# A change to a kernel

A Trainium2 kernel in raw Bass. Each change is traced through the code before it is run; then its result is given, and at the end why.

## The inputs

From the reference program:

~~~python
D_MODEL = 1024
BATCH = 1
SEQ = 256
DEPTH = 2
PLE_DIM = 256
N_EVEN = (DEPTH + 1) // 2
N_ODD = DEPTH // 2
DA_HEADS = 4
DA_HEAD_DIM = 64
DA_V_DIM = 2 * DA_HEAD_DIM
DA_QK_WIDTH = DA_HEADS * 2 * DA_HEAD_DIM
DA_WIDTH = DA_HEADS * DA_V_DIM
ROPE_THETA = 500000.0
ROT_DIM = DA_HEAD_DIM // 4
Q_BLOCK = 128
SC_WIDTH = 512
SC_WIDTH_CONV = 3
EVEN_IN_WIDTH = 3 * DA_QK_WIDTH // 2 * 2 // 2 * 0 + DA_QK_WIDTH * 2 + DA_WIDTH + 3 * SC_WIDTH
GM_WIDTH = D_MODEL
GM_GROUPS = 8
GM_GROUP_CH = GM_WIDTH // GM_GROUPS
GM_CHUNK = 128
D_FF = 2816
N_EXPERTS = 8
TOP_K = 2
MOE_BLOCK = 256
RMS_EPS = 1e-6
LN_EPS = 1e-5
HEAD_DIM = 64
D_MIX = D_MODEL
N_MIXERS = 4
N_GROUP_HEADS = D_MIX // (N_MIXERS * HEAD_DIM)
QB = 128
NEG = -1e30
TINY = 1e-30
BIG = 1e9
SWA_HEADS = N_GROUP_HEADS
SWA_KV_HEADS = 2
SWA_WINDOW = 128
MLA_HEADS = N_GROUP_HEADS
MLA_Q_RANK = 3 * D_MODEL // 16
MLA_KV_RANK = D_MODEL // 8
MLA_NOPE = 64
MLA_ROPE = 32
MLA_V = 64
ROPE_THETA_2 = 10000.0
NSA_CMP_LEN = 32
def setup_inputs(seed=0):
    out = dict(first_inputs(seed))
    for name, value in second_inputs(seed + 1).items():
        if name != "x":
            out[name + "_2"] = value
    return out
def setup_inputs(seed=0):
    import zlib
    import numpy as np
    out = dict(_drawn_inputs(seed))
    spreads = {}
    factors = {'ln_ple': 3.44,
     'c_ln_b': 4.944,
     'norm_mix_g_2': 8.0,
     'norm_mlp_g_2': 4.542,
     'b_ada_2': 2.674,
     'swa_sinks_2': 28.112,
     'mla_q_norm_g_2': 8.0,
     'mla_kv_norm_g_2': 8.0,
     'nsa_cmp_pos_k_2': 8.0,
     'nsa_cmp_pos_v_2': 31.15,
     'nsa_cmp_k_w1_2': 4.334,
     'nsa_cmp_k_w2_2': 4.198,
     'final_norm_g_2': 8.293}
    for name, (base, spread) in spreads.items():
        noise = np.random.default_rng([zlib.crc32(name.encode()), seed]).standard_normal(out[name].shape)
        drawn = base * np.exp(spread * noise) if base else spread * noise
        out[name] = jnp.asarray(drawn.astype(out[name].dtype))
    for name, factor in factors.items():
        out[name] = (out[name] * factor).astype(out[name].dtype)
    return out
~~~

## The kernel

This version passes the check below. Parts that the changes do not touch are left out, as marked.

~~~python
import math
from contextlib import ExitStack
import numpy as np
import concourse.bass as bass
from concourse import mybir
F32 = mybir.dt.float32
F32R = mybir.dt.float32r
I32 = mybir.dt.int32
U32 = mybir.dt.uint32
ALU = mybir.AluOpType
ACT = mybir.ActivationFunctionType
AX = mybir.AxisListType
P = 128
D = 1024
S = 256
KT = D // P
QB = S // P
BANK = 512
# ... lines 19 to 21 left out
PAIRS = 3
MOE_PAIRS = 4
F1 = 2816
NE = 8
# ... lines 26 to 52 left out
W_CIN = W_PLE0 + 5
W_COUT = W_CIN + 8
# ... lines 55 to 88 left out
def buffers_of_halves():
    moe = range(2 * W_MOE, 2 * W_PLE1)
    buffer = [(m - moe.start) % MOE_PAIRS if m in moe else m % PAIRS for m in range(2 * SLOTS)]
    held, before = {}, []
    for m, b in enumerate(buffer):
        before.append(held.get(b, -1))
        held[b] = m
    return buffer, before
# ... lines 97 to 117 left out
for _n, _w in [("gain", 80), ("subln", 1), ("conv", 12), ("invf", 1), ("bs", 8), ("router", 64),
               ("iota", 8), ("c", 8), ("bada", 64), ("mlag", 6), ("pos", 64), ("nsac", 2 * NCMP), ("ident", P),
               ("qscale", 6), ("cmpw2", 2 * 192), ("before", P), ("slot", 2 * P), ("rot0", P), ("rotm", P), ("cosm", S), ("sinm", S),
               ("alibi", 2 * S), ("causal", 2 * S), ("window", 2 * S), ("ple", 4 * S)]:
    COLS[_n] = (_at, _at + _w)
    _at += _w
# ... lines 124 to 130 stand in the diff
SCALED_AT = {k: 3 * i for i, k in enumerate(k for k in range(10) if k not in RAW)}
ROOTS_AT = {2: 5, 3: 7, 5: 12}
NORMS = ["mix0", "ffn0", "ple0", "mix1", "ffn1", "ple1", "b0mix", "b0mlp", "b1mix", "b1mlp"]
def attention_groups(block_layer):
    if block_layer is None:
# ... lines 136 to 149 left out
def build(nc, a, out):
    stream, consts, pos, c_in_row, lam_in, ln_rows, w_s, sinks, bada_rows, fin_row, x_in = (
        a[n] for n in ("stream", "consts", "pos", "c", "lam", "ln_rows", "w_s", "sinks", "bada_rows", "fin_row", "x"))
    with ExitStack() as ctx:
        def sb(name, shape, dt=F32):
            return ctx.enter_context(nc.sbuf_tensor(name, shape, dt))
        def sem(name):
            return ctx.enter_context(nc.semaphore(name))
        ps = ctx.enter_context(nc.psum_tensor("ps", [P, 8, BANK], F32))
        ring = sb("ring", [P, RING, SLOT])
        w_hi = sb("w_hi", [P, PAIRS, HALF], F32R)
        w_lo = sb("w_lo", [P, PAIRS, HALF], F32R)
        x_hi = sb("x_hi", [P, KT, S], F32R)
        x_lo = sb("x_lo", [P, KT, S], F32R)
        h_hi = sb("h_hi", [P, 2, BANK], F32R)
        h_lo = sb("h_lo", [P, 2, BANK], F32R)
        resid = sb("resid", [P, QB, D])
        xT = sb("xT", [P, KT, S])
# ... lines 168 to 172 left out
        ones = sb("ones", [P, P])
        stat = sb("stat", [P, 16])
# ... lines 175 to 189 left out
        top = sb("top", [P, QB, 8])
        topi = sb("topi", [P, QB, 8], U32)
        route = sb("route", [P, QB, 4, 8])
        logit = sb("logit", [P, QB, 8])
        member = sb("member", [P, QB, NE])
        place = sb("place", [P, QB, NE + 1])
# ... lines 196 to 200 left out
        most = sb("most", [P, 8])
# ... lines 202 to 206 left out
        def col(name, a=0, n=None):
            lo, hi = COLS[name]
            return con[:, lo + a:(lo + a + n if n is not None else hi)]
        ident = col("ident")
# ... lines 211 to 216 left out
        v_rows = arena[:, 2048:4096].rearrange("p (b n) -> p b n", b=QB)
# ... lines 218 to 249 left out
        y_hi = nc.alloc_sbuf_tensor_at("y_hi", [P, D], F32R, offset=top_at)
        y_lo = nc.alloc_sbuf_tensor_at("y_lo", [P, D], F32R, offset=top_at + 4 * D)
        y_slots = nc.alloc_sbuf_tensor_at("y_slots", [P, D], F32, offset=top_at)
        x_store = nc.dram_tensor("x_store", (NE * P, D), F32, kind="Internal").ap()
        y_store = nc.dram_tensor("y_store", ((NE - 1) * P, D), F32, kind="Internal").ap()
        pickT = h_hi[:, 0, 256:512]
        probT = nc.alloc_sbuf_tensor_at("probT", [P, 2, 8, P], F32, offset=top_at)
        scratch = xT[:, :, :].rearrange("p k s -> p (k s)")
        blk = scratch[:, 1024:1536].rearrange("p (v l n) -> p v l n", v=2, n=16)
        def half_buffer(m):
            b = BUFFER[m]
            return (w_hi[:, b, :], w_lo[:, b, :]) if b < PAIRS else (w_hi3[:, :], w_lo3[:, :])
# ... lines 262 to 276 left out
        consts_made = sem("consts_made")
        root_asked = sem("root_asked")
        root_ready = sem("root_ready")
        rows_scaled = sem("rows_scaled")
        rowsT_ready = sem("rowsT_ready")
# ... lines 282 to 287 stand in the diff
        out_ready = sem("out_ready")
        squared = sem("squared")
        normed = sem("normed")
        projT_kept = sem("projT_kept")
        vrows_kept = sem("vrows_kept")
# ... lines 293 to 318 left out
        resid_ready = sem("resid_ready")
# ... lines 320 to 328 left out
        logits_ready = sem("logits_ready")
        route_asked = sem("route_asked")
        route_exp = sem("route_exp")
# ... lines 332 to 400 left out
        def bc(ap, n):
            return ap.unsqueeze(2).broadcast_to([ap.shape[0], ap.shape[1], n])
# ... lines 403 to 406 left out
        def _(sp):
            sp.dma_start(resid[:, :, :], x_in.rearrange("(b p) n -> p b n", p=P)).then_inc(resid_in, 16)
# ... lines 409 to 429 left out
        def _(pe):
# ... lines 431 to 437 left out
            unsplit = [None]
            def keep_warm(n, b):
                for _ in range(n):
                    pe.matmul(ps[:, b, :], x_hi[:, 6, 0:P], x_lo[:, 4:6, :].rearrange("p a s -> p (a s)"),
                              start=True, stop=True)
            def rowsT(k):
                def turn(t, f):
                    at = ps[:, 4 + f // 2, (f % 2) * S + t * P:(f % 2) * S + (t + 1) * P]
                    c = slice(f * P, (f + 1) * P)
                    return pe.transpose(at, (resid if k == 6 or k in RAW else rows)[:, t, c], ident)
                def scaled(n):
                    if k in RAW:
# ... lines 450 to 456 stand in the diff
                    turn(0, f)
                scaled(2)
                for f in range(KT):
                    if f == 4:
                        if k in RAW:
                            scaled(3)
                        for late in range(4, KT):
                            turn(0, late)
                        if k not in RAW:
                            scaled(3)
# ... lines 467 to 474 stand in the diff
                    if k == KT - 1:
                        unsplit[0] = None
            def feature_tile(m, b, i):
                w = half_slot(m, KT)
                for k in range(KT):
                    x_tile(k)
                    last = product(ps[:, b, i * S:(i + 1) * S], [v[:, k, :] for v in w],
                                   (x_hi[:, k, :], x_lo[:, k, :]), k == 0, k == KT - 1)
# ... lines 483 to 496 left out
            def row_part(w, t, lhs, b0, start, stop):
                for h in range(2):
                    row_end[0] = product(ps[:, b0 + 2 * t + h, :], [v[:, t * P:(t + 1) * P] for v in lhs],
                                            [v[:, 0, h * BANK:(h + 1) * BANK] for v in w], start, stop)
# ... lines 501 to 717 left out
            def gated_transposes(t):
                pe.wait_ge(gated, t + 1)
                for half in range(2):
                    for i in range(4):
                        f = 4 * half + i
                        last = pe.transpose(ps[:, 2 * t + half, i * P:(i + 1) * P], rows[:, t, f * P:(f + 1) * P], ident)
                    last.then_inc(catT_ready, 1)
            u0, c0 = 2 * (W_CIN + 4), 2 * W_COUT
# ... lines 726 to 729 left out
            for t in range(QB):
                for k in range(5, KT):
                    if t == 0:
                        w.append(half_slot(u0 + k, 1))
                    if (t, k) == (1, KT - 1):
                        gated_transposes(0)
                    row_part(w[k - 5], t, (x_hi[:, k, :], x_lo[:, k, :]), 4, False, k == KT - 1)
# ... lines 737 to 749 left out
                    if (t, k) == (0, 2):
                        gated_transposes(1)
                    row_part(w[k], t, (x_hi[:, k, :], x_lo[:, k, :]), 4, k == 0, False)
                    if t == 1:
                        row_end[0].then_inc(half_done, 1)
# ... lines 755 to 775 stand in the diff
                for half_ in range(2):
                    for i in range(4):
                        f = 4 * half_ + i
                        for t in range(QB):
                            last = pe.matmul(ps[:, 6 + half_, i * P:(i + 1) * P], rows[:, t, f * P:(f + 1) * P],
                                             sel[:, t, :], start=t == 0, stop=t == 1)
                    last.then_inc(w.gather_ready, 1)
            def turn_slots(e):
                pe.wait_ge(x_slots_in, 16 * e)
                for half_ in range(2):
                    for i in range(4):
                        f = 4 * half_ + i
                        last = pe.transpose(ps[:, 6 + half_, i * P:(i + 1) * P], x_slots[:, f * P:(f + 1) * P], ident)
                    last.then_inc(moe.gather_ready, 1)
            def moe_up(m, k0, s, c0):
                w = half_slot(m, 2)
                for i in range(2):
                    k = k0 + i
                    last = product(ps[:, s % 2, :], [v[:, k, c0:c0 + P] for v in (x_hi, x_lo)],
                                   [v[:, i, :] for v in w], k == 0, k == KT - 1)
                last.then_inc(half_done, 1)
            def moe_turn(s):
                pe.wait_ge(moe.hid_ready, s + 1)
                for i in range(2):
                    c = 256 * (s % 2) + i * P
                    last = pe.transpose(ps[:, 2, c:c + P], hid_rows[:, s % 2, i * P:(i + 1) * P], ident)
# ... lines 802 to 1107 left out
        def _(dve):
            steps = [0]
            def link(ins):
                steps[0] += 1
                ins.then_inc(dve_step, 1)
                dve.wait_ge(dve_step, steps[0])
# ... lines 1114 to 1136 left out
            def split_to(m_end):
                for m in range(split_at[0], min(m_end, split_end[0])):
                    if m % 2 == 0:
                        for slot in ada_before(m // 2):
                            fold(slot)
                    dve.wait_ge(hi_ready, m + 1)
                    a = m % 2 * HALF
                    hi, lo = half_buffer(m)
                    q = PLACE["work", m // 2]
                    dve.tensor_tensor(lo, ring[:, q % RING, a:a + HALF], hi.bitcast(F32), ALU.subtract)\
                        .then_inc(lo_ready, 1)
                    split_at[0] = m + 1
# ... lines 1149 to 1155 left out
            def root(src, n, scale, eps):
                dve.tensor_scalar(stat[:, 0:n], src, scale, eps, ALU.mult, ALU.add).then_inc(root_asked, 1)
                roots[0] += 1
                dve.wait_ge(root_ready, roots[0])
# ... lines 1160 to 1162 left out
            def ask_root(k, t):
                if k == 6:
                    sum_of_squares(6, 2 * t + 2)
                    m, q = stat[:, 2 * t:2 * t + 1], stat[:, 2 * t + 1:2 * t + 2]
                    dve.tensor_scalar(m, stat[:, 8 + 2 * t:9 + 2 * t], 1.0 / D, RMS_EPS, ALU.mult, ALU.add)
                    link(dve.tensor_scalar(q, stat[:, 9 + 2 * t:10 + 2 * t], 1.0 / D, None, ALU.mult))
                    ins = dve.scalar_tensor_tensor(out=q, in0=m, scalar=RMS_EPS, in1=q, op0=ALU.mult, op1=ALU.add)
                elif t == 0:
                    if SQUARES[k] == 2:
                        link(dve.tensor_tensor_reduce(out=rows[:, 0, :], in0=resid[:, 0, :], in1=resid[:, 0, :],
                                                      scale=1.0, scalar=0.0, op0=ALU.mult, op1=ALU.add,
                                                      accum_out=stat[:, 8:9]))
                    else:
                        sum_of_squares(k, 1)
                    ins = dve.tensor_scalar(stat[:, 0:1], stat[:, 8:9], 1.0 / D, RMS_EPS, ALU.mult, ALU.add)
                else:
                    sum_of_squares(k, SQUARES[k] - 1)
                    link(dve.tensor_scalar(stat[:, 1:2], stat[:, 9:10], 1.0 / D, RMS_EPS, ALU.mult, ALU.add))
                    sum_of_squares(k, SQUARES[k])
                    ins = dve.scalar_tensor_tensor(out=stat[:, 1:2], in0=stat[:, 10:11], scalar=1.0 / D,
                                                   in1=stat[:, 1:2], op0=ALU.mult, op1=ALU.add)
                ins.then_inc(root_asked, 1)
                roots[0] += 1
                asked[t] = roots[0]
            asked = [0, 0]
            def scale(k, t):
                dve.wait_ge(root_ready, asked[t])
                if k == 10:
                    dve.scalar_tensor_tensor(out=rows[:, t, :], in0=resid[:, t, :], scalar=stat[:, t:t + 1],
                                             in1=ln_g, op0=ALU.mult, op1=ALU.mult).then_inc(out_ready, 1)
                else:
                    r = stat[:, 2 * t + 1:2 * t + 2] if k == 6 else stat[:, t:t + 1]
                    src, dst = (rows, resid) if k == 6 else (resid, rows)
                    if k == 4:
                        dve.wait_ge(moe_gain_in, 16)
                        for c in (slice(0, BANK), slice(BANK, D)):
                            ins = dve.scalar_tensor_tensor(out=rows[:, t, c], in0=resid[:, t, c], scalar=r,
                                                           in1=moe_gain[:, c], op0=ALU.mult, op1=ALU.mult)
                            if (t, c.start) != (0, 0):
                                ins.then_inc(rows_scaled, 1)
                        return
                    for c in [slice(0, D)] if t == 0 else [slice(0, BANK), slice(BANK, D)]:
                        dve.tensor_scalar(dst[:, t, c], src[:, t, c], r, None, ALU.mult).then_inc(rows_scaled, 1)
            def norm(k, gain, shift=None, next_half=None, before=None, between=None, early=False):
                if not early and k not in RAW:
                    ask_root(k, 1)
                if before is not None:
                    before()
                if next_half is not None:
                    split_to(next_half)
                if k not in RAW:
                    scale(k, 1)
                if next_half is not None:
# ... lines 1216 to 1227 stand in the diff
                                      shift[:, f:f + 1], ALU.mult, ALU.add).then_inc(gained, 1)
                turns = {0: (0, 1), 2: (4,), 3: (5,)} if shift is not None else {}
                for f in range(KT):
                    for ahead_ in turns.get(f, ()):
                        modulate(ahead_)
                    dve.wait_ge(normed_hi, KT * NORM_AT[k] + (f + 1 if shift is not None else f // 2 * 2 + 2))
                    hi = x_hi[:, f, :].bitcast(F32)
                    if shift is not None:
                        if f in OWN_TILES:
                            dve.wait_ge(gained, GAINED_AT[k] + OWN_TILES.index(f) + 1)
                        else:
                            dve.wait_ge(modulated, 4 * (k - 6) + ACT_TILES.index(f) + 1)
                        ins = dve.tensor_tensor(x_lo[:, f, :], xT[:, f, :], hi, ALU.subtract)
                    else:
                        ins = dve.scalar_tensor_tensor(out=x_lo[:, f, :], in0=ps[:, 4 + f // 2, (f % 2) * S:(f % 2 + 1) * S],
                                                       scalar=gain[:, f:f + 1], in1=hi, op0=ALU.mult, op1=ALU.subtract)
                    ins.then_inc(normed, 1)
            def gain(k):
                return col("gain", 8 * k, 8)
            branches = [0]
            def add_branch(k, end, gate=None, first_half=0, b0=4):
                split_to(2 * end)
                branches[0] += 1
                for t in range(QB):
# ... lines 1252 to 1256 left out
                    if gate is not None:
                        link(dve.tensor_tensor(rows[:, t, :], src, gate, ALU.mult))
                        src = rows[:, t, :]
                    soon = gate is None or first_half
                    if t == 0:
# ... lines 1262 to 1275 stand in the diff
                ask_root(k, 1)
            def attention_parts(layer):
                groups = attention_groups(layer)
                base = GROUP_BASE[0 if layer is None else layer + 1]
                def soften(i):
# ... lines 1281 to 1293 left out
                    if kind in ("diff", "mla"):
                        table = col("causal", qb * S, kw)
                    else:
                        table = {"swa": col("window", qb * S, kw), "nsac": col("nsac", qb * NCMP, NCMP)}\
                            .get(kind, col("alibi", qb * S, kw))
                    for u in range(4):
                        o = head_of(kind, u)
                        slope = SLOPES[{"swa": 0, "moba": 2}.get(kind, 1) + 3 * o]
                        scale = {"mla": 96.0 ** -0.5, "diff": 0.125}.get(kind, slope)
# ... lines 1303 to 1375 left out
            def keep_gated(t):
                for half in range(2):
                    dve.wait_ge(catT_hi, 2 + 2 * t + half + 1)
                    at = slice(None), slice(4 * half, 4 * half + 4), slice(t * P, (t + 1) * P)
                    dve.tensor_tensor(x_lo[at], ps[:, 2 * t + half, :].rearrange("p (f s) -> p f s", f=4),
                                      x_hi[at].bitcast(F32), ALU.subtract).then_inc(catT_kept, 1)
            def keep_cat(count, before, gain=None):
                for n in range(count):
                    dve.wait_ge(catT_hi, before + n + 1)
# ... lines 1385 to 1394 left out
            def first_heads(before):
                for t in range(QB):
                    dve.wait_ge(catT_hi, before + t + 1)
                    hi, lo = (v.rearrange("p (a b) s -> p a b s", b=2)[:, 0:4:3, :, t * P:(t + 1) * P]
                              for v in (x_hi, x_lo))
                    dve.tensor_tensor(lo, ps[:, t, :].rearrange("p (a b s) -> p a b s", a=2, b=2), hi.bitcast(F32),
                                      ALU.subtract).then_inc(catT_kept, 1)
            def two_heads(f0, b, before):
                dve.wait_ge(catT_hi, before + 1)
                hi, lo = (v[:, f0:f0 + 2, :].rearrange("p f (t s) -> p t f s", t=2) for v in (x_hi, x_lo))
                dve.tensor_tensor(lo, ps[:, b, :].rearrange("p (t f s) -> p t f s", t=2, f=2), hi.bitcast(F32),
                                  ALU.subtract).then_inc(catT_kept, 1)
# ... lines 1407 to 1411 left out
            def scale_columns(l, i):
                dve.wait_ge(ada_taken, 2 * l + i + 1)
                dve.scalar_tensor_tensor(out=modg[:, i, :], in0=ada[:, 16 * i + 8:16 * i + 16], scalar=1.0,
                                         in1=gain(6 + 2 * l + i), op0=ALU.add, op1=ALU.mult).then_inc(modg_ready, 1)
                dve.wait_ge(modg_ready, 2 * l + i + 1)
            dve.memset(ones[:, :], 1.0).then_inc(consts_made, 1)
# ... lines 1418 to 1515 left out
            dve.tensor_scalar(stat[:, 0:8], stat[:, 8:16], 1.0 / P, RMS_EPS, ALU.mult, ALU.add).then_inc(root_asked, 1)
            roots[0] += 1
            split_to(reach(2 * (W_BCH + 4) + 1))
            dve.wait_ge(root_ready, roots[0])
# ... lines 1520 to 1538 left out
            def split_ple(layer):
                split(h_hi[:, 0, :], h_lo[:, 0, :], col("ple", 2 * S * layer, 2 * S)).then_inc(ple_split, 1)
# ... lines 1541 to 1544 left out
            def ple(layer, k, last=None):
# ... lines 1546 to 1548 left out
                for t in range(QB):
# ... lines 1550 to 1553 left out
                    for half in range(2):
# ... lines 1555 to 1558 left out
                        ins.then_inc(resid_ready, 1)
                        if last is not None and half == 1:
                            dve.wait_ge(resid_ready, 4 * (k - 1) + 2 * t + 2)
# ... lines 1562 to 1576 left out
            for t in range(QB):
                dve.wait_ge(gelu_done, 2 * t + 2)
                for half in range(2):
                    ins = dve.bn_stats(bn[:, t, half, :], v_rows[:, t, half * BANK:(half + 1) * BANK])
                link(ins)
                link(dve.bn_aggr(mv[:, t, :], bn[:, t].rearrange("p a b -> p (a b)")))
                link(dve.tensor_copy(stat[:, 8 + t:9 + t], mv[:, t, 1:2]))
            dve.tensor_scalar(stat[:, 4:6], stat[:, 8:10], 1.0, LN_EPS, ALU.mult, ALU.add).then_inc(root_asked, 1)
            roots[0] += 1
            split_to(reach(u0 + 1))
            dve.wait_ge(root_ready, roots[0])
            dve.wait_ge(ln_in, 16 * 3)
            for t in range(QB):
                split_to(reach(u0 + 2 * t + 1))
                link(dve.tensor_scalar(v_rows[:, t, :], v_rows[:, t, :], mv[:, t, 0:1], stat[:, 4 + t:5 + t],
                                       ALU.subtract, ALU.mult))
                link(dve.tensor_tensor(v_rows[:, t, :], v_rows[:, t, :], ln_g, ALU.mult))
                split_to(reach(u0 + 2 * t + 2))
                dve.tensor_tensor(v_rows[:, t, :], v_rows[:, t, :], ln_b, ALU.add).then_inc(vn_ready, 1)
            split_to(reach(u0 + 5))
            for t in range(QB):
                for half in range(2):
                    dve.wait_ge(gelu_done, 4 + 2 * t + half + 1)
                    dve.wait_ge(spatial_ready, 2 * t + half + 1)
                    for i in range(4):
                        g = 4 * half + i
                        ins = dve.scalar_tensor_tensor(out=rows[:, t, g * P:(g + 1) * P],
                                                       in0=ps[:, 2 * t + half, i * P:(i + 1) * P],
                                                       scalar=col("bs", g, 1), in1=u_rows[:, t, g * P:(g + 1) * P],
                                                       op0=ALU.add, op1=ALU.mult)
                ins.then_inc(gated, 1)
                split_to(reach(u0 + 6 + 2 * t))
# ... lines 1609 to 1626 stand in the diff
            link(dve.reciprocal(prob[3], prob[2]))
            dve.tensor_tensor(prob[4], prob[1], prob[3], ALU.mult)
            for t in range(QB):
                for n in range(2):
                    ins = dve.tensor_scalar(route[:, t, 2 + n, :], col("iota"), route[:, t, 0, n:n + 1],
                                            None, ALU.is_equal)
            link(ins)
            link(dve.tensor_tensor(member[:, :, :], route[:, :, 2, :], route[:, :, 3, :], ALU.add))
            for t in range(QB):
                for n in range(2):
                    dve.tensor_copy(chosen[:, t, n, :], route[:, t, 2 + n, :])
                    ins = dve.tensor_scalar(route[:, t, 2 + n, :], route[:, t, 2 + n, :], route[:, t, 1, 3 + n:4 + n],
                                            None, ALU.mult)
# ... lines 1640 to 1651 stand in the diff
            dve.wait_ge(routed, 1)
            def select(w, n):
                rank = col("slot", w.chunk * P, P)
                e = slice(n, n + 1) if isinstance(n, int) else bass.ds(n, 1)
                for t in range(QB):
                    pl = place[:, t, e]
# ... lines 1658 to 1661 left out
            def take(w, counts, c0=0):
                for h in range(2):
                    dve.wait_ge(w.gathered_hi, counts[h])
                    f = slice(4 * h, 4 * h + 4)
                    dve.tensor_tensor(x_lo[:, f, c0:c0 + P], ps[:, 6 + h, :].rearrange("p (f c) -> p f c", f=4), x_hi[:, f, c0:c0 + P].bitcast(F32),
                                      ALU.subtract).then_inc(w.gathered_lo, 1)
            def find_spots():
                over, at = spots[:, 0], spots[:, 1]
                dve.tensor_scalar(over, place[:, :, 0:NE], float(P), float(1 << 16), ALU.is_ge, ALU.mult)
                link(dve.scalar_tensor_tensor(out=at, in0=rep(col("iota"), QB), scalar=float(P), in1=place[:, :, 0:NE],
# ... lines 1672 to 1676 left out
                link(dve.tensor_reduce(spot.rearrange("p b c -> p (b c)"), chosen.rearrange("p b c e -> p (b c) e"),
                                       AX.X, ALU.add))
                dve.tensor_copy(spot_i[:, :, :], spot[:, :, :]).then_inc(spots_ready, 1)
            def merge_picked(t, n):
# ... lines 1681 to 1684 left out
                dve.scalar_tensor_tensor(out=resid[:, t, :], in0=picked[:, t, n, :], scalar=route[:, t, 1, 3 + n:4 + n],
                                         in1=resid[:, t, :], op0=ALU.mult, op1=ALU.add).then_inc(tokens_merged, 1)
            def moe_lo(s):
                dve.wait_ge(moe.hidT_hi, s + 1)
                c = 256 * (s % 2)
                dve.tensor_tensor(h_lo[:, s % 2, 0:256], ps[:, 2, c:c + 256], h_hi[:, s % 2, 0:256].bitcast(F32),
                                  ALU.subtract).then_inc(moe.hidT_lo, 1)
# ... lines 1692 to 1724 left out
            def more_experts(w):
                select(w, 0)
                take(w, [1, 2])
                dve.memset(most[:, 2:3], 0.0).then_inc(w.merged, 1)
# ... lines 1729 to 1732 left out
            def expert(w, turn, x, at):
                def e(per, plus):
                    return turn * (2 * per) + (x * per + plus)
                def ahead(halves):
                    for m in range(at[0], min(x * EH + halves + PAIRS, BODY)):
                        dve.wait_ge(w.hi_ready, turn * BODY + (2 * w.first + m + 1))
                        a = m % 2 * HALF
                        dve.tensor_tensor(w_lo[:, m % PAIRS, :], ring[:, m // 2 % RING, a:a + HALF],
                                          w_hi[:, m % PAIRS, :].bitcast(F32), ALU.subtract).then_inc(w.lo_ready, 1)
                        at[0] = m + 1
                def lo(j):
                    dve.wait_ge(w.hidT_hi, e(J1, j + 1))
                    c = 256 * (j % 2)
                    dve.tensor_tensor(h_lo[:, j % 2, 0:256], ps[:, 2, c:c + 256], h_hi[:, j % 2, 0:256].bitcast(F32),
                                      ALU.subtract).then_inc(w.hidT_lo, 1)
# ... lines 1748 to 1775 left out
            def gain_finals(t):
                dve.wait_ge(fin_in, 16)
                dve.tensor_tensor(rows[:, t, :], resid[:, t, :], ln_g, ALU.mult).then_inc(finals_gained, 1)
# ... lines 1779 to 1785 left out
            with dve.If(fitting(dve)):
                split_y(NE - 1)
                split_to(2 * W_PLE1 + 1)
                for t in range(QB):
                    moe_merge(NE - 1, t).then_inc(resid_ready, 2)
# ... lines 1791 to 1794 left out
            with dve.Else():
# ... lines 1796 to 1801 left out
                dve.memset(most[:, 1:2], 0.0).then_inc(resid_ready, 4)
# ... lines 1803 to 1912 left out
        def _(act):
            steps = [0]
            def link(ins):
                steps[0] += 1
                ins.then_inc(act_step, 1)
                act.wait_ge(act_step, steps[0])
            split_at, split_end = [0], [2 * W_PLE1]
            def split_to(m_end):
                for m in range(split_at[0], min(m_end, split_end[0])):
                    q, a = PLACE["work", m // 2], m % 2 * HALF
                    act.wait_ge(landed[q % RING], 16 * (q // RING + 1))
                    if BEFORE[m] >= 0:
                        act.wait_ge(half_done, BEFORE[m] + 1)
                    act.activation(half_buffer(m)[0], ring[:, q % RING, a:a + HALF], ACT.Copy).then_inc(hi_ready, 1)
                    split_at[0] = m + 1
# ... lines 1928 to 1930 left out
            def square(src, junk, n):
                act.activation(junk, src, ACT.Square, accum_out=stat[:, n:n + 1]).then_inc(squared, 1)
            def roots_of(k):
                act.wait_ge(root_ready, ROOTS_AT[k] + 2)
            def square_rows(k, splits=None):
                added = 4 * (k - 1)
                halves = [slice(h * BANK, (h + 1) * BANK) for h in range(2)]
                if k == 6:
                    for t in range(QB):
                        act.wait_ge(resid_ready, added + 2 * t + 2)
                        square(resid[:, t, :], scratch[:, t * D:(t + 1) * D], 8 + 2 * t)
                        act.wait_ge(finals_gained, t + 1)
                        act.wait_ge(squared, sum(SQUARES[:k]) + 2 * t + 1)
                        square(rows[:, t, :], scratch[:, t * D:(t + 1) * D], 9 + 2 * t)
                        if t == 0:
                            split_to(splits)
                    return
                if SQUARES[k] == 3:
                    act.wait_ge(resid_ready, added + 2)
                    square(resid[:, 0, :], scratch[:, 0:D], 8)
                if splits is not None:
                    split_to(splits)
                for h in range(2):
                    if k:
                        act.wait_ge(resid_ready, added + 3 + h)
                    square(resid[:, 1, halves[h]], scratch[:, D + h * BANK:D + (h + 1) * BANK], 9 + h)
            def norm_hi(k, splits=None, between=None):
# ... lines 1958 to 1963 left out
                def tile_(f):
                    act.wait_ge(rowsT_ready, 4 * k + f // 2 + 1)
# ... lines 1966 to 1973 left out
                for f in range(KT):
                    if k < 6:
                        ins = act.activation(x_hi[:, f, :], tile_(f), ACT.Copy, scale=col("gain", 8 * k + f, 1))
                    else:
                        if f in turns:
                            modulate(turns[f])
                        if f in OWN_TILES:
                            act.wait_ge(gained, GAINED_AT[k] + OWN_TILES.index(f) + 1)
# ... lines 1982 to 1994 left out
            act.activation(csilu[:, :], col("c"), ACT.Silu).then_inc(csilu_ready, 1)
            def keep_tiles(dst, count, n0, first=0):
                for s in range(first, count):
                    slots_done(n0 + s + 1)
                    act.activation(dst[:, 2 * s:2 * s + 2, :].rearrange("p a s -> p (a s)"),
                                   ps[:, s % 4, :], ACT.Copy).then_inc(projT_kept, 1)
# ... lines 2001 to 2016 left out
            def attention_parts(layer):
# ... lines 2018 to 2030 left out
                def keep(i):
# ... lines 2032 to 2038 left out
                    act.activation(probT[0:kp, g % 2, 0:4 * nkb, :].rearrange("p a b -> p (a b)"),
                                   bank(4, 2)[0:kp, 0:4 * nkb * P], ACT.Copy).then_inc(probT_kept, 1)
                return exps, keep
            def keep_heads(gain):
                for t in range(QB):
                    act.wait_ge(catT_ready, t + 1)
                    act.activation(h_hi[:, :, :].rearrange("p a (b s) -> p (a b) s", b=2)[:, :, t * P:(t + 1) * P],
                                   ps[:, 4 + 2 * t, :].rearrange("p (f s) -> p f s", f=4),
                                   ACT.Copy, scale=gain).then_inc(catT_hi, 1)
            def keep_cat(count, before, gain=None):
                for n in range(count):
                    act.wait_ge(catT_ready, before + n + 1)
                    t, half = (n, 0) if count == 2 else (n // 2, n % 2)
                    act.activation(x_hi[:, 4 * half:4 * half + 4, t * P:(t + 1) * P],
                                   ps[:, 4 + 2 * t + half, :].rearrange("p (f s) -> p f s", f=4),
                                   ACT.Copy, scale=1.0 if gain is None else gain).then_inc(catT_hi, 1)
            def first_heads(before):
                for t in range(QB):
                    act.wait_ge(catT_ready, before + t + 1)
# ... lines 2058 to 2060 left out
            def two_heads(f0, b, before):
                act.wait_ge(catT_ready, before + 1)
                act.activation(x_hi[:, f0:f0 + 2, :].rearrange("p f (t s) -> p t f s", t=2),
                               ps[:, b, :].rearrange("p (t f s) -> p t f s", t=2, f=2), ACT.Copy).then_inc(catT_hi, 1)
# ... lines 2065 to 2075 left out
            act.activation(lam[:, 2:4], lam[:, 0:2], ACT.Exp).then_inc(lam_exp, 1)
            slots_done(W_V + 2)
            act.activation(v1.rearrange("p b n -> p (b n)"), bank(0, 2), ACT.Copy).then_inc(vrows_kept, 1)
# ... lines 2079 to 2110 left out
            def ple(layer):
                slots_done((W_PLE0, W_PLE1)[layer] + 4)
                roots_of((2, 5)[layer])
                for b in range(4):
                    act.activation(rows[:, b // 2, (b % 2) * BANK:(b % 2 + 1) * BANK], ps[:, b, :], ACT.Sigmoid,
                                   scale=stat[:, b // 2:b // 2 + 1]).then_inc(ple_gated, 1)
# ... lines 2117 to 2125 left out
            norm_hi(3, 2 * W_CIN + PAIRS)
# ... lines 2127 to 2130 left out
            act.dma_start(x_store.rearrange("(e p) n -> p e n", p=P),
                          x_slots.unsqueeze(1).broadcast_to([P, NE, D])).then_inc(store_cleared, 16)
            def gelu(dst, b0, t):
                for half in range(2):
                    act.activation(dst[:, t, half * BANK:(half + 1) * BANK], ps[:, b0 + 2 * t + half, :], ACT.Gelu,
                                   scale=stat[:, t:t + 1]).then_inc(gelu_done, 1)
            def keep_gated(t):
                for half in range(2):
                    act.wait_ge(catT_ready, 2 + 2 * t + half + 1)
                    act.activation(x_hi[:, 4 * half:4 * half + 4, t * P:(t + 1) * P],
                                   ps[:, 2 * t + half, :].rearrange("p (f s) -> p f s", f=4), ACT.Copy).then_inc(catT_hi, 1)
# ... lines 2142 to 2145 left out
            gelu(v_rows, 0, 0)
            split_to(reach(u0))
            gelu(v_rows, 0, 1)
# ... lines 2149 to 2151 left out
            split_to(reach(u0 + 7))
            keep_gated(0)
            act.wait_ge(half_done, u0 + KT)
            gelu(u_rows, 4, 1)
            split_to(reach(u0 + KT))
# ... lines 2157 to 2167 stand in the diff
                    f = slice(4 * h, 4 * h + 4)
                    act.activation(x_hi[:, f, c0:c0 + P], ps[:, 6 + h, :].rearrange("p (f c) -> p f c", f=4), ACT.Copy)\
                        .then_inc(w.gathered_hi, 1)
            def moe_hi(s):
                act.wait_ge(moe.hidT_ready, s + 1)
                c = 256 * (s % 2)
                act.activation(h_hi[:, s % 2, 0:256], ps[:, 2, c:c + 256], ACT.Copy).then_inc(moe.hidT_hi, 1)
            def keep_y(e):
# ... lines 2176 to 2179 left out
                for h in range(2):
                    act.activation(to[:, h * BANK:(h + 1) * BANK], ps[:, 4 + h, :], ACT.Copy).then_inc(moe.y_kept, 1)
            def moe_step(s):
# ... lines 2183 to 2191 left out
                if e == NE - 1 and j == 5:
                    act.wait_ge(moe.selT_ready, 1)
                    act.activation(pickT, ps[:, 3, 0:256], ACT.Copy).then_inc(moe.selT_kept, 1)
# ... lines 2195 to 2202 left out
            def expert(w, turn, x, at):
                def e(per, plus):
                    return turn * (2 * per) + (x * per + plus)
                def ahead(halves):
                    for m in range(at[0], min(x * EH + halves + PAIRS, BODY)):
# ... lines 2208 to 2210 left out
                        if m >= PAIRS:
                            act.wait_ge(w.done, turn * BODY + (2 * w.first + m + 1 - PAIRS))
# ... lines 2213 to 2219 left out
                def hi(j):
                    act.wait_ge(w.hidT_ready, e(J1, j + 1))
                    c = 256 * (j % 2)
                    act.activation(h_hi[:, j % 2, 0:256], ps[:, 2, c:c + 256], ACT.Copy).then_inc(w.hidT_hi, 1)
# ... lines 2224 to 2265 left out
            for l in range(2):
# ... lines 2267 to 2276 left out
                act.activation(v2.rearrange("p b n -> p (b n)"), bank(4, 2), ACT.Copy).then_inc(vrows_kept, 1)
# ... lines 2278 to 2284 left out
                def keep_queries():
                    act.wait_ge(half_done, h0 + 2 * B_SMALL + 1)
                    act.activation(qm.rearrange("p h s -> p (h s)"), bank(2, 2), ACT.Copy).then_inc(mlaheads_kept, 1)
# ... lines 2288 to 2291 left out
                def keep_values():
                    act.wait_ge(half_done, h0 + 2 * B_SMALL + 2)
                    act.activation(vm.rearrange("p b n -> p (b n)"), bank(2), ACT.Copy).then_inc(mlaheads_kept, 1)
# ... lines 2295 to 2298 left out
                def keep_columns():
                    act.wait_ge(cmpT_ready, l + 1)
                    act.activation(hidc[:, :, 0:NCMP], ps[:, 7, 0:32].rearrange("p (v n) -> p v n", v=2)[:, :, 0:NCMP],
                                   ACT.Copy).then_inc(cmpact_ready, 1)
                def keep_blocks():
                    act.wait_ge(cmp_ready, l + 1)
                    link(act.activation(kcmp[:, 0:NCMP], ps[:, 7, 32:32 + NCMP], ACT.Copy))
                    act.activation(vcmp[0:NCMP, :], ps[0:NCMP, 7, 64:128], ACT.Copy).then_inc(cmp_kept, 1)
# ... lines 2307 to 2353 left out
        def _(pool):
# ... lines 2355 to 2357 left out
            def root(at, w):
                pool.wait_ge(root_asked, roots[0] + 1)
                pool.tensor_tensor(stat[:, at:at + w], stat[:, at:at + w], neghalf[:, 0:w], ALU.pow)\
                    .then_inc(root_ready, 1)
# ... lines 2362 to 2512 left out
    half = 8
# ... lines 2514 to 2519 left out
    con["router"] = row_tiles(np.asarray(i["router_w"])[0], KT)
# ... lines 2521 to 2597 left out
~~~

## The check

Each version is built for the chip and then run in the instruction-level simulator with its race detector on. The run must end, and the outputs must be finite and agree with the reference within bounds. A version can fail by a data race, a semaphore race, a deadlock, NaN or inf, wrong values, a read of memory that it has not written, or a refusal by the build. The simulator fills memory that was never written with NaN and refuses most reads of bytes that still belong to an earlier tile.

## Change 1, to the kernel above

~~~diff
--- before.py
+++ after.py
@@ -124,7 +124,7 @@
 NCOLS = _at
 FIRST_COLS = COLS["cmpw2"][0]
 NORM_AT = {k: i for i, k in enumerate((0, 1, 2, 3, 5, 6, 7, 8, 9))}
-GAINED_AT = {4: 0, 6: 4, 7: 8, 8: 12, 9: 16}
+GAINED_AT = {6: 0, 7: 4, 8: 8, 9: 12}
 OWN_TILES, ACT_TILES = (0, 1, 4, 5), (2, 3, 6, 7)
 SQUARES = (2, 3, 3, 3, 3, 3, 4, 3, 3, 3, 3)
 RAW = (2, 3, 5)
@@ -282,6 +282,7 @@
         gained = sem("gained")
         normed_hi = sem("normed_hi")
         first_rows = sem("first_rows")
+        router_rows = sem("router_rows")
         finals_gained = sem("finals_gained")
         modg_ready = sem("modg_ready")
         modulated = sem("modulated")
@@ -450,7 +451,7 @@
                         pe.wait_ge(resid_ready, 4 * (k - 1) + 1 + n)
                     else:
                         pe.wait_ge(rows_scaled, SCALED_AT[k] + n)
-                if k in (1, 4, 6, 7, 9):
+                if k in (1, 6, 7, 9):
                     keep_warm(18, 6 if k in (7, 9) else 2)
                 scaled(1)
                 for f in range(4):
@@ -467,8 +468,7 @@
                     last = turn(1, f)
                     if f % 2:
                         last.then_inc(rowsT_ready, 1)
-                if k != 4:
-                    unsplit[0] = KT * NORM_AT[k]
+                unsplit[0] = KT * NORM_AT[k]
             def x_tile(k):
                 if unsplit[0] is not None:
                     pe.wait_ge(normed, unsplit[0] + k + 1)
@@ -755,21 +755,27 @@
             for k in (3, 4):
                 row_tile(c0 + k, (x_hi[:, k, :], x_lo[:, k, :]), 4, False, False)
             last_rows(c0 + 5, [(x_hi[:, k, :], x_lo[:, k, :]) for k in range(5, KT)], 4, False)
-            rowsT(4)
-            keep_warm(4, 2)
-            pe.wait_ge(gained, GAINED_AT[4] + 4)
+            for t in range(QB):
+                for half in range(2):
+                    pe.wait_ge(resid_ready, 4 * 3 + (2, 3 + half)[t])
+                    for i in range(4):
+                        f = 4 * half + i
+                        last = pe.transpose(ps[:, 2 * t + half, i * P:(i + 1) * P], resid[:, t, f * P:(f + 1) * P], ident)
+                    last.then_inc(rowsT_ready, 1)
             for t in range(QB):
                 for k in range(KT):
-                    last = pe.matmul(ps[:, 0, t * 8:(t + 1) * 8], xT[:, k, t * P:(t + 1) * P],
+                    if k % 4 == 0:
+                        pe.wait_ge(router_rows, 2 * t + k // 4 + 1)
+                    last = pe.matmul(ps[:, 4, t * 8:(t + 1) * 8], xT[:, k, t * P:(t + 1) * P],
                                      col("router", k * 8, 8), start=k == 0, stop=k == KT - 1)
-            last.then_inc(logits_ready, 1)
+                last.then_inc(logits_ready, 1)
             keep_warm(18, 2)
             pe.wait_ge(member_ready, 1)
-            pe.matmul(ps[:, 1, 0:8], col("before"), member[:, 0, :], start=True, stop=True)
-            pe.matmul(ps[:, 1, 8:16], col("before"), member[:, 1, :], start=True, stop=False)
-            pe.matmul(ps[:, 1, 8:16], ones[:, :], member[:, 0, :], start=False, stop=True)
+            pe.matmul(ps[:, 5, 0:8], col("before"), member[:, 0, :], start=True, stop=True)
+            pe.matmul(ps[:, 5, 8:16], col("before"), member[:, 1, :], start=True, stop=False)
+            pe.matmul(ps[:, 5, 8:16], ones[:, :], member[:, 0, :], start=False, stop=True)
             for t in range(QB):
-                last = pe.matmul(ps[:, 1, 16:24], ones[:, :], member[:, t, :], start=t == 0, stop=t == 1)
+                last = pe.matmul(ps[:, 5, 16:24], ones[:, :], member[:, t, :], start=t == 0, stop=t == 1)
             last.then_inc(ranks_ready, 1)
             def gather(w, ready):
                 pe.wait_ge(w.sel_ready, ready)
@@ -1216,12 +1222,6 @@
                     split_to(next_half + 1)
                 if between is not None:
                     between()
-                if k == 4:
-                    for b in range(4):
-                        dve.wait_ge(rowsT_ready, 4 * k + b + 1)
-                        dve.tensor_copy(xT[:, 2 * b:2 * b + 2, :].rearrange("p f s -> p (f s)"), ps[:, 4 + b, :])\
-                            .then_inc(gained, 1)
-                    return
                 def modulate(f):
                     dve.wait_ge(rowsT_ready, 4 * k + f // 2 + 1)
                     dve.tensor_scalar(xT[:, f, :], ps[:, 4 + f // 2, (f % 2) * S:(f % 2 + 1) * S], gain[:, f:f + 1],
@@ -1262,14 +1262,14 @@
                         dve.tensor_tensor(resid[:, t, :], resid[:, t, :], src, ALU.add).then_inc(resid_ready, 2)
                         if first_half:
                             split_to(2 * end + first_half)
-                    if t == (0 if soon else 1) and k not in RAW:
+                    if t == (0 if soon else 1) and k not in RAW and k != 4:
                         ask_root(k, 0)
                     if t == 1:
                         for h in range(2):
                             c = slice(h * BANK, (h + 1) * BANK)
                             dve.tensor_tensor(resid[:, t, c], resid[:, t, c], src[:, c], ALU.add)\
                                 .then_inc(resid_ready, 1)
-                if k not in RAW:
+                if k not in RAW and k != 4:
                     scale(k, 0)
             def late_roots(k):
                 ask_root(k, 0)
@@ -1609,18 +1609,21 @@
                 keep_gated(t)
                 if t == 0:
                     split_to(reach(u0 + 7))
+            link(dve.tensor_tensor(col("router").rearrange("p (k e) -> p k e", e=NE),
+                                   col("router").rearrange("p (k e) -> p k e", e=NE), bc(gain(4), NE), ALU.mult))
             add_branch(4, W_COUT + 4, first_half=1)
-            norm(4, gain(4))
-            dve.wait_ge(logits_ready, 1)
-            link(dve.tensor_copy(logit[:, :, :].rearrange("p b e -> p (b e)"), ps[:, 0, 0:16]))
+            ask_root(4, 0)
+            scale(4, 0)
             for t in range(QB):
+                if t == 1:
+                    ask_root(4, 1)
+                dve.wait_ge(logits_ready, t + 1)
+                link(dve.tensor_copy(logit[:, t, :], ps[:, 4, t * 8:(t + 1) * 8]))
                 link(dve.max(top[:, t, :], logit[:, t, :]))
+                dve.tensor_tensor(route[:, t, 1, 0:1], top[:, t, 1:2], top[:, t, 0:1], ALU.subtract)\
+                    .then_inc(route_asked, 1)
                 link(dve.max_index(topi[:, t, :], top[:, t, :], logit[:, t, :]))
                 link(dve.tensor_copy(route[:, t, 0, :], topi[:, t, :]))
-                ins = dve.tensor_tensor(route[:, t, 1, 0:1], top[:, t, 1:2], top[:, t, 0:1], ALU.subtract)
-                if t == 0:
-                    link(ins)
-            ins.then_inc(route_asked, 1)
             dve.wait_ge(route_exp, 2)
             prob = [route[:, :, 1, n:n + 1].rearrange("p b o -> p (b o)") for n in range(5)]
             link(dve.tensor_scalar(prob[2], prob[1], 1.0, None, ALU.add))
@@ -1640,12 +1643,13 @@
             link(ins)
             link(dve.tensor_tensor(route[:, :, 2, :], route[:, :, 2, :], route[:, :, 3, :], ALU.add))
             dve.memset(most[:, 0:1], 0.0).then_inc(member_ready, 1)
+            scale(4, 1)
             dve.wait_ge(ranks_ready, 1)
             dve.tensor_copy(gate[:, :, 0:NE], route[:, :, 2, :])
-            link(dve.tensor_copy(place[:, :, 0:NE], ps[:, 1, 0:16].rearrange("p (b e) -> p b e", b=QB)))
+            link(dve.tensor_copy(place[:, :, 0:NE], ps[:, 5, 0:16].rearrange("p (b e) -> p b e", b=QB)))
             dve.memset(gate[:, :, NE:NE + 1], 0.0)
             dve.memset(place[:, :, NE:NE + 1], -1.0)
-            link(dve.tensor_reduce(most[:, 0:1], ps[:, 1, 16:24], AX.X, ALU.max))
+            link(dve.tensor_reduce(most[:, 0:1], ps[:, 5, 16:24], AX.X, ALU.max))
             link(dve.tensor_copy(most_i[:, :], most[:, 0:1]))
             link(dve.tensor_scalar(member[:, :, :], member[:, :, :], -1000.0, 1000.0, ALU.mult, ALU.add))
             dve.tensor_tensor(place[:, :, 0:NE], place[:, :, 0:NE], member[:, :, :], ALU.add).then_inc(routed, 1)
@@ -2157,11 +2161,23 @@
             act.wait_ge(vn_ready, 2)
             act.dma_start(moe_gain, ln_rows[2].partition_broadcast(P)).then_inc(moe_gain_in, 16)
             keep_gated(1)
+            act.wait_ge(resid_ready, 4 * 3 + 2)
+            square(resid[:, 0, :], v_rows.rearrange("p b n -> p (b n)")[:, 0:D], 8)
             split_to(2 * (W_COUT + 4) + 1)
-            square_rows(4, 2 * (W_COUT + 4) + PAIRS)
-            act.wait_ge(route_asked, 1)
             for t in range(QB):
-                act.activation(route[:, t, 1, 1:2], route[:, t, 1, 0:1], ACT.Exp).then_inc(route_exp, 1)
+                for half in range(2):
+                    act.wait_ge(rowsT_ready, 4 * 4 + 2 * t + half + 1)
+                    act.activation(xT[:, 4 * half:4 * half + 4, t * P:(t + 1) * P],
+                                   ps[:, 2 * t + half, :].rearrange("p (f s) -> p f s", f=4), ACT.Copy)\
+                        .then_inc(router_rows, 1)
+            for half in range(2):
+                square(resid[:, 1, half * BANK:(half + 1) * BANK], v_rows.rearrange("p b n -> p (b n)")[:, D + half * BANK:D + (half + 1) * BANK], 9 + half)
+            split_to(2 * (W_COUT + 4) + PAIRS)
+            act.wait_ge(root_ready, 12)
+            for t in range(QB):
+                act.wait_ge(route_asked, t + 1)
+                act.activation(route[:, t, 1, 1:2], route[:, t, 1, 0:1], ACT.Exp, scale=stat[:, t:t + 1])\
+                    .then_inc(route_exp, 1)
             def take(w, counts, c0=0):
                 for h in range(2):
                     act.wait_ge(w.gather_ready, counts[h])
~~~

### Trace

1. Hunks in order.
- `GAINED_AT` drops key 4, and the others shift down by 4. `router_rows` is a new semaphore.
- `rowsT` loses its k=4 warm-up, and `unsplit` is now set unconditionally.
- PE: `rowsT(4)`, `keep_warm(4, 2)` and the `gained` wait go. Eight transposes per t go from `resid` into banks 0..3. Router matmuls move from bank 0 to bank 4, with `logits_ready` incremented per t. Rank matmuls move from bank 1 to bank 5.
- DVE: the k=4 copy to `xT` goes. `add_branch` skips root and scale for k=4. The `router` columns are multiplied by `gain(4)`. Logits and `route_asked` are now per t. `scale(4, 1)` moves behind `member_ready`. Ranks are read from bank 5.
- ACT: squares use `v_rows` as junk, four copies go into `xT`, there is a wait `root_ready, 12`, and Exp gains `scale=stat[:, t:t + 1]`.

2. Counts of `gained`. The k=4 copies gave four increments, and all are removed. Norms 6 to 9 each give four (`OWN_TILES`), so bases 0, 4, 8, 12 fit. The PE wait on `GAINED_AT[4]` is gone too, so no printed line uses the missing key.

3. `rows_scaled` and `unsplit`. `SCALED_AT` gives 0:0, 1:3, 4:6, 6:9. `scale(4,0)` still gives one increment and `scale(4,1)` two, so k=6 still starts at 9. No `rowsT(4)` call remains printed, so the unconditional `unsplit` assignment only serves the other norms.

4. Transposes. `pe.wait_ge(resid_ready, 4 * 3 + (2, 3 + half)[t])` gives 14, 14, 15, 16. `add_branch(4)` adds 2 after t=0 and then 1 per half, giving 14, 15, 16. Each half transposes only its own 512 columns. Banks 0..3 were last read by `keep_gated` on ACT and DVE. The DVE part waits on `catT_hi` from ACT and precedes the add in the DVE FIFO, so wait 14 covers both readers.

5. ACT copies. For t=0, half=0 the wait is 17, and for t=1, half=1 it is 20. PE increments `rowsT_ready` four times from base 16. PSUM column i*P belongs to f = 4*half+i, and the destination `xT[:, 4*half:4*half+4, t*P:(t+1)*P]` has the same order. The matmul waits `router_rows` at k=0 and k=4: 1, 2, 3, 4. Each wait covers the half of `xT` it reads.

6. Squares. `square(resid[:, 0, :], ...)` waits for 14. The row-1 squares have no `resid_ready` wait of their own. ACT has passed `rowsT_ready` 20, which PE raised after `resid_ready` 16, so the reads are ordered. The count stays three, columns 8, 9, 10, as `SQUARES[4]` needs. The junk `v_rows` was last read by the spatial work, and the `gated` and `catT_ready` chain follows that. Other views of the arena are in left-out lines.

7. Could the root wait deadlock? `ROOTS_AT[3]` is 7, norm 3 ends at 9, the layer-norm root makes 10, and norm 4 makes 11 and 12. This agrees with `ROOTS_AT[5]` = 12. DVE asks for 12 at t=1, after `logits_ready` 1, and needs ACT's row-1 squares. ACT issues those before its wait for 12. PE's new lines wait only for `resid_ready` and `router_rows` up to there. ACT's split to `2 * (W_COUT + 4) + 1` comes after the row-0 square. DVE's split awaits it after already having raised `resid_ready` to 14. No cycle appears.

8. Arithmetic. Router rows times `gain(4)` on unscaled `resid` gives the logit divided by the positive root factor, so the order of experts holds. Exp of the difference times `stat[:, t]` restores the factor, and `stat[:, 0:2]` are ready at 12. `bc(gain(4), NE)` is [P, 8, 8] over k, matching column k*8+e. The multiply precedes `add_branch`, so PE's wait on `resid_ready` covers it. The filling of the gain columns is in left-out lines.

9. Late `scale(4, 1)`. It waits `root_ready` for `asked[1]` = 12 and writes `rows[:, 1]` before `routed`. A gather waits on `w.sel_ready`. Its increment is not printed, but `select` is placed after this code on DVE. The earlier transposes that read `rows` precede `keep_gated`, so the overwrite is safe.

10. Bank 5. DVE read banks 4 and 5 in the t=0 add, before `resid_ready` 14. Rank matmuls wait for `member_ready`, and DVE reads the results only after `ranks_ready`, which follows the last of them. `keep_warm(18, 2)` writes bank 2 after `router_rows` 4, so ACT's reads there have ended.

11. Bank 4 for the logits. Both t write it: `ps[:, 4, t * 8:(t + 1) * 8]`. For t=0 eight matmuls write columns 0..7, then `last.then_inc(logits_ready, 1)` gives 1. PE goes on to t=1 and waits `router_rows` 3, later 4, then writes columns 8..15. DVE, on `dve.wait_ge(logits_ready, t + 1)` with t=0, runs `link(dve.tensor_copy(logit[:, t, :], ps[:, 4, t * 8:(t + 1) * 8]))`, a read of columns 0..7 on all 128 partitions. Is that read ordered against PE's t=1 writes?

12. PE's t=1 writes depend on `router_rows` 3 and 4, raised by ACT after `rowsT_ready` 19 and 20. Those depend on PE transposes and `resid_ready` 16, all before DVE's logit copy. No PE wait follows from the copy of t=0. In the other direction, DVE needs only `logits_ready` 1, which says nothing about the t=1 matmuls. The two accesses are unordered. The columns differ, but the bank and all quadrants are the same. The Trainium skill (PSUM, bank collisions) says a TensorE write and a VectorE read of one bank and quadrant at once raise a collision, disjoint columns included, and must be guarded by bank. The old code raised `logits_ready` only after both t.

13. Could DVE's delay make it harmless? `scale(4, 0)` and a root round trip precede the copy, so PE may often have finished t=1. That is timing, not a semaphore. Elsewhere the kernel guards whole banks: DVE waits `f // 2 * 2 + 2` in `norm`, until ACT has read both tiles of a bank.

14. Has-written bits: the t=1 `start` clears bank 4's bits but not the t=0 data, whose group is already complete. Values would be right without a collision.

15. Weighing. Counts, arithmetic and progress all hold as far as printed. The one fault found is bank 4, written by PE for t=1 while DVE may read t=0's logits with nothing between them. The forecast is a PSUM bank conflict reported as a race. The remaining doubt is whether the detector reports unordered same-bank accesses that touch different columns and may not coincide in time.

Verdict before the run: it fails with a data race (chance of passing: 32 in 100).

### Result

The version deadlocked.

~~~text
DeadlockException: Deadlock detected!
simulate(): machine quiescent with 49 timeline(s) still parked — deadlock:
  core 0 I-15802: parked on SemWait { wait: SyncWait { sync_type: semaphore, id: 106, ant_name: Some("hi_ready"), wait_mode: sem_ge_imm, wait_value: Some(128), wait_reg: None }, receive_overhead_ns: 7 }
  core 0 I-20359: parked on SemWait { wait: SyncWait { sync_type: semaphore, id: 161, ant_name: Some("resid_ready"), wait_mode: sem_ge_imm, wait_value: Some(14), wait_reg: None }, receive_overhead_ns: 8 }
  core 0 I-241: parked on SemWait { wait: SyncWait { sync_type: semaphore, id: 107, ant_name: Some("lo_ready"), wait_mode: sem_ge_imm, wait_value: Some(128), wait_reg: None }, receive_overhead_ns: 0 }
  core 0 I-24562: parked on SemWait { wait: SyncWait { sync_type: semaphore, id: 119, ant_name: Some("root_asked"), wait_mode: sem_ge_imm, wait_value: Some(11), wait_reg: None }, receive_overhead_ns: 35 }
[cut]
~~~

## Trying a fix

DVE is parked on `hi_ready` 128, the wait of `split_to` for m=127; `add_branch(4, W_COUT + 4, first_half=1)` opens with `split_to(2 * end)`, before either add. Only ACT raises `hi_ready`, and it is parked at the new `resid_ready` wait, 4 * 3 + 2 = 14, with `split_to(2 * (W_COUT + 4) + 1)` behind its square. The increment to 14 comes from the t=0 add, so each waits for the other. `lo_ready` 128 and `root_asked` 11 (Pool) follow from it. The list is cut; `reach` is left out, so that ACT's earlier splits ended at m=126 is likely. The repair must supply hi halves up to 2 * end before ACT waits for 14. Moving the split back in front of the wait does so and also serves the `first_half` split.

~~~diff
--- before.py
+++ after.py
@@ -2162,7 +2162,7 @@
             act.dma_start(moe_gain, ln_rows[2].partition_broadcast(P)).then_inc(moe_gain_in, 16)
             keep_gated(1)
+            split_to(2 * (W_COUT + 4) + 1)
             act.wait_ge(resid_ready, 4 * 3 + 2)
             square(resid[:, 0, :], v_rows.rearrange("p b n -> p (b n)")[:, 0:D], 8)
-            split_to(2 * (W_COUT + 4) + 1)
             for t in range(QB):
                 for half in range(2):
~~~

ACT again splits through half 2 * (W_COUT + 4) before it needs `resid_ready`, as in the passing kernel, so DVE and PE can finish the output tiles and DVE can raise 14. No count changes. The deadlock may have hidden the unordered accesses to bank 4 of step 12, or a clash of the `v_rows` junk with a left-out arena view. Whether the detector reports disjoint columns of one bank is the main doubt. Chance of passing: 66 in 100.

The patched version failed with a data race.

~~~text
PsumBankConflict: PSUM bank conflict (core 0): DVE READ(ps) and the earlier PE WRITE(ps) both use PSUM bank 4, partitions 0-31, and nothing orders them: the earlier instruction is PE instruction #2582 and engine DVE is only synchronized with PE instructions through #2574. Two engines may not access one 2048-byte PSUM bank within the same 32-partition quadrant at the same time, reads included and whether or not their bytes overlap (here partitions 0-127 on PE and 0-127 on DVE): the bank is one single-ported RAM per partition and the hardware does not arbitrate. On trn2 the NEFF runs to completion and NRT reports TRAINIUM_NC_ERROR_TYPE_PSUM_COLLISION (NRT_EXEC_COMPLETED_WITH_ERR, code 1004), a colliding read can return corrupted data and a colliding Activation or DVE write is mostly dropped; measured for every pairing of a PE write, an Activation read or write and a DVE read or write in one block, clean across quadrants and across banks. Order the two with a semaphore wait, or put them on different banks. (neuron-cc's scheduler fences such pairs, in a pass concourse does not run; Tile 
~~~

### A second try, on top of the first

The first fault is gone: the run gets past the `resid_ready` 14 wait, and the bank conflict that the deadlock hid now shows. It is the one of steps 11 and 12. PE #2582 against #2574 is a distance of eight, the matmuls of t=1; DVE's copy for t=0 is ordered only through `logits_ready` 1, while PE goes on writing columns 8..15 of bank 4. The change exposed this by raising `logits_ready` per t. A repair must order the two or part their banks. A PE wait for DVE's copy would need a new semaphore, and raising `logits_ready` only at the end would undo the change. `4 + 2 * t` puts t=1 into bank 6, whose add (likely b0 + 2 * t) ended before `resid_ready` 16, which PE has awaited. Writer and reader must both move; the transposes already use one bank per half, and the ranks are read only after their last matmul.

~~~diff
--- before.py
+++ after.py
@@ -767,5 +767,5 @@
                     if k % 4 == 0:
                         pe.wait_ge(router_rows, 2 * t + k // 4 + 1)
-                    last = pe.matmul(ps[:, 4, t * 8:(t + 1) * 8], xT[:, k, t * P:(t + 1) * P],
+                    last = pe.matmul(ps[:, 4 + 2 * t, t * 8:(t + 1) * 8], xT[:, k, t * P:(t + 1) * P],
                                      col("router", k * 8, 8), start=k == 0, stop=k == KT - 1)
                 last.then_inc(logits_ready, 1)
@@ -1619,5 +1619,5 @@
                     ask_root(4, 1)
                 dve.wait_ge(logits_ready, t + 1)
-                link(dve.tensor_copy(logit[:, t, :], ps[:, 4, t * 8:(t + 1) * 8]))
+                link(dve.tensor_copy(logit[:, t, :], ps[:, 4 + 2 * t, t * 8:(t + 1) * 8]))
                 link(dve.max(top[:, t, :], logit[:, t, :]))
                 dve.tensor_tensor(route[:, t, 1, 0:1], top[:, t, 1:2], top[:, t, 0:1], ALU.subtract)\
~~~

DVE reads bank 4 while PE writes bank 6, and `logits_ready` 2 orders the second copy after all of PE's writes there. Bank 6 is next written by the gather, whose `w.sel_ready` wait likely follows DVE's copies. No semaphore count changes. What remains is a third fault behind this one: the late `scale(4, 1)`, the `v_rows` junk, or a left-out reader of bank 6. Chance of passing: 80 in 100.

The patched version passed the check.

The patched version passed; it was not run on a chip. The first run showed the first patch clears the deadlock, the second that bank 6 clears the conflict, so both faults are cured. Given up is the early row-0 square: it now waits for one half more than DVE's first split needs. "would need a new semaphore" is false: `route_asked` 1 already follows the t=0 copy. Bank 6's earlier reader and later writer rest on left-out lines.

## Why change 1 failed

Each queue stops at its own wait, as the code shows, so an engine that waits for a partner's semaphore must first hand over whatever the partner needs in order to raise it. Before the change, ACT's split came ahead of the wait inside `square_rows(4, ...)`. A chip would hang too, because neither semaphore could advance. That is not run.

The second fault falls under the Trainium skill's PSUM page: two engines' accesses are kept apart by bank and quadrant, not by address. One `logits_ready` after both t gave that order before.

The trace in hindsight. Step 7 went wrong: "DVE's split awaits it after already having raised `resid_ready` to 14". It looked only at the inner `split_to(2 * end + first_half)`, which does follow the first add. The printed first line of `add_branch`, `split_to(2 * end)`, runs before it. Listing ACT's new order beside that line, the wait and then the split, shows the cycle. Step 15's claim that progress holds falls with it.

Steps 11 to 13 named a real second fault, which the run after the first try reported. That also settles step 15's doubt: the checker does report unordered accesses to disjoint columns of one bank. The deadlock came first and hid it. The patched version does not have it, since t=1 has its own bank. The forecast missed the order in which the two faults would show, because step 7 had cleared the first.

To carry over. When a change moves a wait ahead of an engine's work that feeds another engine, here ACT's `split_to`, read the partner's helper from its first line and check that it does not need that work before it raises the awaited semaphore. When one count is split into one per step, check that the next step's writes use another PSUM bank, or another 32-partition quadrant, than the other engine's read that the count releases, or wait for that read.
